# A change to a kernel

A Trainium2 kernel in raw Bass. Each change is traced through the code before it is run; then its result is given, and at the end why.

## The inputs

From the reference program:

~~~python
D_MODEL = 1024
BATCH = 1
SEQ = 512
DEPTH = 1
D_MIX = D_MODEL
ATT_WIDTH = D_MIX // 2
HGRN_WIDTH = D_MIX - ATT_WIDTH
ATT_HEADS = 4
ATT_VDIM = ATT_WIDTH // ATT_HEADS
ATT_QKDIM = ATT_VDIM // 2
HGRN_HEADS = 4
HGRN_VDIM = HGRN_WIDTH // HGRN_HEADS
HGRN_EXPAND = 128
HGRN_FDIM = HGRN_HEADS * HGRN_EXPAND
N_GROUPS = 4
EXPERTS_PER_GROUP = 8
TOP_K = 2
D_EXPERT = 512
ROPE_THETA = 10000.0
NORM_EPS = 1e-6
SUBLN_EPS = 1e-5
Q_BLOCK = 128
CHUNK = 64
IN_COLS = 3 * ATT_WIDTH + 3 * HGRN_FDIM + 2 * HGRN_WIDTH
kernel_name = 'hymba_diffattn_hgrn2_hmoe_encoder'
_drawn_inputs = setup_inputs
def setup_inputs(seed: int = 0) -> dict:
    key = jax.random.key(seed)
    ks = jax.random.split(key, 20)
    f32 = jnp.float32
    nrm = lambda k, shp, s: jax.random.normal(k, shp, f32) * s
    L, D, G, E, F = DEPTH, D_MODEL, N_GROUPS, EXPERTS_PER_GROUP, D_EXPERT
    return {
        'x': nrm(ks[0], (BATCH, SEQ, D), 1.0),
        'w_in': nrm(ks[1], (L, D, IN_COLS), D ** -0.5),
        'w_out': nrm(ks[2], (L, D_MIX, D), D_MIX ** -0.5),
        'g_mix': 1.0 + nrm(ks[3], (L, D), 0.02),
        'lam_params': nrm(ks[4], (L, 4, ATT_QKDIM), 0.1),
        'subln_g': 1.0 + nrm(ks[5], (L, ATT_VDIM), 0.02),
        'hgrn_gnorm_g': 1.0 + nrm(ks[6], (L, HGRN_VDIM), 0.02),
        'hgrn_lb': nrm(ks[7], (2, L + 1, HGRN_FDIM), 0.1),
        'g_ffn': 1.0 + nrm(ks[8], (L, D), 0.02),
        'w_gr': nrm(ks[9], (L, D, G), D ** -0.5),
        'b_gr': nrm(ks[10], (L, G), 0.01),
        'w_er': nrm(ks[11], (L, G, D, E), D ** -0.5),
        'b_er': nrm(ks[12], (L, G, E), 0.01),
        'w_gate': nrm(ks[13], (L, G, E, D, F), D ** -0.5),
        'w_up': nrm(ks[14], (L, G, E, D, F), D ** -0.5),
        'w_down': nrm(ks[15], (L, G, E, F, D), F ** -0.5),
        'g_final': 1.0 + nrm(ks[16], (D,), 0.02),
    }
def setup_inputs(seed=0):
    import zlib
    import numpy as np
    out = dict(_drawn_inputs(seed))
    spreads = {}
    factors = {'lam_params': 91.472,
     'subln_g': 8.564,
     'hgrn_gnorm_g': 12.247,
     'hgrn_lb': 6.718,
     'b_gr': 24.059,
     'b_er': 19.931,
     'g_final': 23.401,
     'g_ffn': 5.352}
    for name, (base, spread) in spreads.items():
        noise = np.random.default_rng([zlib.crc32(name.encode()), seed]).standard_normal(out[name].shape)
        drawn = base * np.exp(spread * noise) if base else spread * noise
        out[name] = __import__('jax').numpy.asarray(drawn.astype(out[name].dtype))
    for name, factor in factors.items():
        out[name] = (out[name] * factor).astype(out[name].dtype)
    return out
~~~

## The kernel

This version passes the check below. Parts that the changes do not touch are left out, as marked.

~~~python
from contextlib import ExitStack
import concourse.bass as bass
import numpy as np
from concourse import mybir
ALU = mybir.AluOpType
ACT = mybir.ActivationFunctionType
F32 = mybir.dt.float32
F32R = mybir.dt.float32r
I32 = mybir.dt.int32
X = mybir.AxisListType.X
P = 128
T = 512
D = 1024
NT = T // P
NK = D // P
H = 4
HD = 128
QD = 64
SLICES = 8
NG, NE, NX = 4, 8, 32
F = 512
NF = F // P
CAP = 64
MAXB = (2 * T - NX) // CAP + NX + 1
PREF = 2
TABW = MAXB + PREF
LEVELS = (64, 32, 16, 8, 4, 2)
NOPAIR = 1 << 20
SCALE = float(QD) ** -0.5
LAMBDA_INIT = 0.2
NEG = -3.0e38
def small_constants():
# ... lines 33 to 40 left out
    named = {
# ... lines 42 to 46 left out
        "ropes": np.concatenate([-sin, sin], -1).transpose(1, 0, 2).reshape(P, -1),
        "key4": every(np.arange(NG, 0, -1)),
        "key8": every(np.arange(NE, 0, -1)),
        "base": every(CAP * np.arange(NX)),
        "thr": every(CAP * np.arange(1, T // CAP)),
# ... lines 52 to 76 left out
def wait_apart(eng, held, n, *waits):
    waits = [(sem, v if isinstance(v, int) else eng.to_reg(v)) for sem, v in waits]
    eng.wait_ge(held, n)
    for sem, v in waits:
        eng.wait_ge(sem, v)
def encoder_block(nc, a, out):
    const_at = small_constants()[1]
    scratch_h = nc.dram_tensor("normed_rows", [T, D], F32, kind="Internal").ap()
    scratch_y = nc.dram_tensor("pair_rows", [2 * T, D], F32, kind="Internal").ap()
# ... lines 86 to 93 left out
    with ctx:
        KB = 1024
        base = (nc.sbuf_base + 31) // 32 * 32
        end = nc.sbuf_usable_end - base
        def region(start, stop):
            cursor = [start]
            def place(name, shape, dt=F32):
                size = 4 * int(np.prod(shape))
                at = cursor[0]
                cursor[0] += (size + 31) // 32 * 32
                assert cursor[0] <= stop, (name, cursor[0], stop)
                return nc.alloc_sbuf_tensor_at(name, [P, *shape], dt, offset=base + at)
            return place
        x_sb = region(0, 16 * KB)("x_sb", [NT, D])
        mixer_x = region(0, 16 * KB)
        decay = mixer_x("decay", [2, 8, P])
        ke = mixer_x("ke", [2, 7, P])
        hT = region(16 * KB, 32 * KB)("hT", [NK, T])
        WE = 3 * NK * F
        ring_at = region(32 * KB, 128 * KB)
        ring = [ring_at(f"ring{p}", [WE]) for p in range(2)]
        front0 = region(32 * KB, 80 * KB)
        sums_sb = front0("sums_sb", [2, 8, P], F32R)
        picks_sb = front0("picks_sb", [2, 8, P])
        probs = front0("probs", [2, 2, T])
        probsT = front0("probsT", [2, T])
        picked = front0("picked", [8, P])
        turned = front0("turned", [5, T])
        pairs_sb = front0("pairs_sb", [2, P])
        kend = front0("kend", [2, P])
        state = front0("state", [P])
        sums_raw = region(32 * KB, 40 * KB)("sums_raw", [2, 8, P])
        front1 = region(80 * KB, 128 * KB)
        w_sb = front1("w_sb", [NK * SLICES * P])
        qk = front1("qk", [NT, 2 * HD])
        vq = front1("vq", [NT, 2 * HD])
        ig = front1("ig", [NT, 2 * HD])
        lng = front1("lng", [NT, 2, P])
        lng_lo = region(124 * KB, 128 * KB)("lng_lo", [NT, 2, P], F32R)
        x_part = region(80 * KB + 4 * NK * SLICES * P, 128 * KB)("x_part", [NT - 1, D])
        y_pairs = region(32 * KB, 64 * KB)("y_pairs", [NT, 2, D])
        keep = region(128 * KB, end)
        cst = keep("cst", [sum(n for _, n in const_at.values())])
        counters = keep("counters", [2, P], F32R)
        g_ffn = keep("g_ffn_sb", [D])
        g_fin = keep("g_fin_sb", [D])
        cols = keep("cols", [NK + 2])
        lam = keep("lam", [8])
        stat = keep("stat", [64])
        br = keep("br", [NG + NX])
        tab_token = keep("tab_token", [TABW, 1], I32)
        tab_pair = keep("tab_pair", [TABW, 1], I32)
        tab_weight = keep("tab_weight", [TABW, 1])
        eid = keep("eid", [MAXB - NX + 1], I32)
        idx_g = keep("idx_g", [2, 1], I32)
        idx_s = keep("idx_s", [2, 1], I32)
        wslot = keep("wslot", [2, 1])
        done_flag = keep("done_flag", [8])
        shared = 128 * KB + sum(
            (4 * n + 31) // 32 * 32 for n in
            (sum(n for _, n in const_at.values()), 2 * P, D, D, NK + 2, 8, 64, NG + NX, TABW, TABW, TABW,
             MAXB - NX + 1, 2, 2, 2, 8))
        front2 = region(shared, end)
        catT = front2("catT", [2 * H, T])
        qe = front2("qe", [3, 8, P])
        x2_pad = front2("x2_pad", [KB])
        lb1 = x2_pad[:, :].rearrange("p (d n) -> p d n", d=2)
        sg = front2("sg", [NT, 4, P])
        lb = front2("lb", [2, H * HD])
        oa = front2("oa", [NT, P])
        oh = front2("oh", [NT, P])
        square = front2("square", [D])
        junk = square[:, 576:704]
        turn = square[:, 704:960].rearrange("p (m f) -> p m f", m=4)
        dec = front2("dec", [8])
        lng_hi = front2("lng_hi", [NT, 2, P], F32R)
        va_now = front2("va_now", [NT, P])
        hi_now = front2("hi_now", [NT, P])
        gate_now = front2("gate_now", [NT, P])
        route_at = region(shared + 32 * KB, end)
        x2 = region(shared + 16 * KB, shared + 32 * KB)("x2", [NT, D])
        moe = region(shared, shared + 32 * KB)
        xg = [moe(f"xg{p}", [D]) for p in range(2)]
        xT = [moe(f"xT{p}", [NK, CAP]) for p in range(2)]
        sl = [moe(f"sl{p}", [F]) for p in range(2)]
        hid = [moe(f"hid{p}", [F]) for p in range(2)]
        hidT = [moe(f"hidT{p}", [NF, CAP]) for p in range(2)]
        ysb = [moe(f"ysb{p}", [D]) for p in range(2)]
        wr = region(shared, shared + 16 * KB)
        logit = route_at("logit", [NT, NG + NX])
        r_a = route_at("r_a", [NT * NX])
        r_b = route_at("r_b", [NT * NX])
        r_c = route_at("r_c", [NT * NX])
        po = route_at("po", [2, NT, NX])
        member = route_at("member", [NT, NX], F32R)
        slot = route_at("slot", [NT, NX])
        wide = route_at("wide", [512])
        scan = [route_at(f"scan{n}", [16 + NX]) for n in range(2)]
        table_at = region(shared + 4 * KB, shared + 16 * KB)
        in_place = table_at("in_place", [2 * NT, P])
        values = table_at("values", [2 * NT, 3, TABW])
        lgT = route_at("lgT", [NT, P])
        rs = route_at("rs", [96])
        ps = ctx.enter_context(nc.psum_tensor("ps", [P, 8, 512], F32))
        def cc(name):
            o, n = const_at[name]
            return cst[:, o:o + n]
        ident, before, ones = cc("ident"), cc("before"), cc("ones")
        router = wr("router", [NK, NG + NX])
        extra_gate = region(16 * KB, 32 * KB)("extra_gate", [NK * F])
        extra_rest = region(shared + 32 * KB, end)("extra_rest", [2 * NK * F])
        def sem(name):
            return ctx.enter_context(nc.semaphore(name))
        first_in = sem("first_in")
        const_in = sem("const_in")
        x_in = [sem(f"x_in{j}") for j in range(NT)]
        x_again = sem("x_again")
        tables_in = sem("tables_in")
        w_landed = [sem(f"w_landed{n}") for n in range(2)]
        wout_in = [sem(f"wout_in{n}") for n in range(2)]
        router_in = sem("router_in")
        rows_out = sem("rows_out")
        gate_in = [sem(f"gate_in{p}") for p in range(2)]
        up_in = [sem(f"up_in{p}") for p in range(2)]
        down_in = [sem(f"down_in{p}") for p in range(2)]
        extra_in = [sem(f"extra_in{n}") for n in range(3)]
        gathered = [sem(f"gathered{p}") for p in range(2)]
        scattered = [sem(f"scattered{p}") for p in range(2)]
        y_in = [sem(f"y_in{j}") for j in range(NT)]
        stored = sem("stored")
        prep = sem("prep")
        lb_exp = sem("lb_exp")
        x_sq = sem("x_sq")
        x_rstd = sem("x_rstd")
        x_normed = sem("x_normed")
        x_turned = sem("x_turned")
        hT_ready = sem("hT_ready")
        head_done = sem("head_done")
        projected = sem("projected")
        p0_left = sem("p0_left")
        p1_left = sem("p1_left")
        roped = sem("roped")
        raised = sem("raised")
        gated = sem("gated")
        silued = sem("silued")
        logged = sem("logged")
        split = sem("split")
        taken = sem("taken")
        turned_ps = sem("turned_ps")
        turned_sb = sem("turned_sb")
        scored = sem("scored")
        att_steps = sem("att_steps")
        att_exp = sem("att_exp")
        probsT_ps = sem("probsT_ps")
        probsT_sb = sem("probsT_sb")
        att_pv = sem("att_pv")
        att_o = sem("att_o")
        sums_ps = sem("sums_ps")
        decayed = sem("decayed")
# ... lines 253 to 273 left out
        residual = sem("residual")
        f_sq = sem("f_sq")
        f_rstd = sem("f_rstd")
        f_normed = sem("f_normed")
# ... lines 278 to 310 left out
        N_FIRST, N_CONST = 2, 9
        FIRST = P + 8
        STEPS = 8
        chunk_of = lambda i: i if i < NT else 2 * NT - 1 - i
        s_before = lambda i: i - (i > NT - 1)
        LAST = (NT - 1, 2 * NT - 1)
        PARTS = (2, 2, 2, 2, 1, 1, 1, 1, 1, 1, 0, 0, 2)
        parts_of = [range(sum(PARTS[:s]), sum(PARTS[:s + 1])) for s in range(len(PARTS))]
        LAST_PARTS = (0, 2, 2, 2, 1, 1, 1, 1, 1, 1, 1, 1, 2)
        last_parts_of = [range(sum(LAST_PARTS[:s]), sum(LAST_PARTS[:s + 1])) for s in range(len(PARTS))]
        last_pieces_of = [[u // 2 for u in r if u % 2] for r in last_parts_of]
        EARLY = [k for k in range(2 * H) if k % H < H - 1]
        LATE = [k for k in range(2 * H) if k % H == H - 1]
        BEGUN = range(2, 6)
        part_x = lambda j: x_part[:, j, :] if j < NT - 1 else x2_pad[:, :]
        pieces_of = [[u // 2 for u in r if u % 2] for r in parts_of]
        gates_of = [[q for q in p if q >= NT] for p in [[]] + pieces_of]
        gates_of = gates_of[:-2] + [gates_of[-2] + gates_of[-1]]
        turns_of = [[q for q in p if q < NT] for p in pieces_of]
        @block.sync
        def _(sp):
            def load_x(j):
                sp.dma_start(x_sb[:, j, :], x_tiles[:, j, :]).then_inc(x_in[j], 16)
            load_x(0)
            sp.dma_start(cst[:, 0:FIRST], a["c_small"][:, 0:FIRST]).then_inc(first_in, 16)
            sp.dma_start(cols[:, 0:NK], a["g_mix"][0].rearrange("(k p) -> p k", p=P),
                         allow_slow_non_contiguous=True).then_inc(first_in, 16)
            def load_head(h, n):
                for k in range(NK):
                    at = (2 * k + n) * 4 * P
                    sp.dma_start(w_sb[:, at:at + 4 * P].rearrange("p (s c) -> p s c", s=4),
                                 w_in[k, :, 4 * n:4 * n + 4, h, :]).then_inc(w_landed[n], 16)
            load_head(0, 0)
            for j in range(1, NT):
                load_x(j)
            sp.dma_start(cst[:, FIRST:], a["c_small"][:, FIRST:]).then_inc(const_in, 16)
            sp.dma_start(cols[:, NK:NK + 1], a["subln_g"][0].rearrange("(p o) -> p o", o=1),
                         allow_slow_non_contiguous=True).then_inc(const_in, 16)
            sp.dma_start(cols[:, NK + 1:NK + 2], a["hgrn_gnorm_g"][0].rearrange("(p o) -> p o", o=1),
                         allow_slow_non_contiguous=True).then_inc(const_in, 16)
            sp.dma_start(square[:, 0:4 * QD], a["lam_params"].rearrange("l a b -> l (a b)").to_broadcast([P, 4 * QD])).then_inc(const_in, 16)
            for d in range(2):
                for r, to in ((0, lb[:, d, :]), (1, lb1[:, d, :])):
                    sp.dma_start(to, a["hgrn_lb"][d, r:r + 1, :].to_broadcast([P, H * HD])).then_inc(const_in, 16)
            sp.dma_start(br[:, 0:NG], a["b_gr"].to_broadcast([P, NG])).then_inc(const_in, 16)
            load_head(0, 1)
            for d in range(2):
                sp.dma_start(sums_raw[:, d, :, :], a["c_sums"][d]).then_inc(tables_in, 16)
                sp.dma_start(picks_sb[:, d, :, :], a["c_picks"][d]).then_inc(tables_in, 16)
            sp.dma_start(br[:, NG:], a["b_er"].rearrange("l g e -> l (g e)").to_broadcast([P, NX])).then_inc(tables_in, 16)
            sp.dma_start(g_ffn[:, :], a["g_ffn"].to_broadcast([P, D])).then_inc(tables_in, 16)
            sp.dma_start(g_fin[:, :], a["g_final"].rearrange("(o n) -> o n", o=1).to_broadcast([P, D])).then_inc(tables_in, 16)
            with sp.Fori(1, H) as h:
                for n in range(2):
                    sp.wait_ge(projected, h * 8 - 4 + 4 * n)
                    load_head(h, n)
            sp.wait_ge(projected, H * 8)
            for k in EARLY + LATE:
                sp.dma_start(w_sb[:, k * D:(k + 1) * D], w_out[:, k, :]).then_inc(wout_in[k in LATE], 16)
            sp.wait_ge(turned_ps, 5 * H - 3)
            sp.wait_ge(taken, 3 * H)
            for j in range(NT):
                sp.dma_start(part_x(j), x_tiles[:, j, :]).then_inc(x_again, 16)
            sp.wait_ge(head_done, H)
            sp.wait_ge(cat_a, H)
            def load_in(q, e, half):
                at = half * (NK // 2) * F
                sp.dma_start(ring[q][:, at:at + NK // 2 * F], w_gate[e][:, at:at + NK // 2 * F]).then_inc(gate_in[q], 16)
                sp.dma_start(ring[q][:, NK * F + at:NK * F + at + NK // 2 * F],
                             w_up[e][:, at:at + NK // 2 * F]).then_inc(up_in[q], 16)
            def load_down(q, e):
                sp.dma_start(ring[q][:, 2 * NK * F:], w_down[e]).then_inc(down_in[q], 16)
            for half in range(2):
                load_in(0, 0, half)
            load_down(0, 0)
            sp.wait_ge(mixed, 2 * NT)
            sp.dma_start(router[:, :, 0:NG], a["w_gr"][0].rearrange("(k p) g -> p k g", p=P)).then_inc(router_in, 16)
            for g in range(NG):
                sp.dma_start(router[:, :, NG + g * NE:NG + (g + 1) * NE],
                             a["w_er"][0, g].rearrange("(k p) e -> p k e", p=P)).then_inc(router_in, 16)
            for half in range(2):
                load_in(1, 1, half)
            sp.wait_ge(residual, NT)
            load_down(1, 1)
            for j in range(NT):
                sp.wait_ge(f_normed, j + 1)
                sp.dma_start(scratch_h[j * P:(j + 1) * P, :], x2[:, j, :]).then_inc(rows_out, 16)
            sp.wait_ge(logitsT_ps, NT)
            sp.dma_start(extra_gate[:, :], w_gate[2]).then_inc(extra_in[0], 16)
            sp.wait_ge(routed, 1)
            for p in range(2):
                sp.wait_ge(gathered[p], 16)
            sp.dma_start(extra_rest[:, 0:NK * F], w_up[2]).then_inc(extra_in[1], 16)
            sp.dma_start(extra_rest[:, NK * F:], w_down[2]).then_inc(extra_in[2], 16)
            def refill(q, e, done):
                sp.wait_ge(gate_up_half, done)
                load_in(q, e, 0)
                sp.wait_ge(gate_up, done)
                load_in(q, e, 1)
                sp.wait_ge(down_done, done)
                load_down(q, e)
            refill(0, 3, 1)
            refill(1, 4, 2)
            with sp.Fori(2, NX // 2 - 1) as t:
                refill(0, 2 * t + 1, 2 * t)
                refill(1, 2 * t + 2, 2 * t + 1)
            refill(0, NX - 1, NX - 2)
            more = sp.value_load(eid[0:1, MAXB - NX:MAXB - NX + 1], min_val=0, max_val=MAXB - NX)
            with sp.Fori(NX // 2, MAXB // 2) as t:
                for p in range(2):
                    with sp.If(2 * t + (p - NX) < more):
                        e = sp.value_load(eid[0:1, bass.ds(2 * t + (p - NX), 1)], min_val=0, max_val=NX - 1)
                        refill(1 - p, e, 2 * t + p - 1)
            sp.wait_ge(all_scattered, 1)
            pair_tiles = scratch_y.rearrange("(j p c) d -> p j c d", p=P, c=2)
            for j in range(NT):
                sp.dma_start(y_pairs[:, j, :, :], pair_tiles[:, j, :, :]).then_inc(y_in[j], 16)
            for j in range(NT):
                sp.wait_ge(l_out, j + 1)
                sp.dma_start(out_tiles[:, j, :], x_sb[:, j, :]).then_inc(stored, 16)
            sp.wait_ge(stored, NT * 16)
        @block.gpsimd
        def _(pool):
            def rsqrt(dst, src):
                return pool.tensor_tensor(dst, src, cc("power")[:, 0:dst.shape[-1]], ALU.pow)
            def rstd(h, squared, done, at, eps):
                total, mean, to = (stat[:, n + at:n + at + 4] for n in (12, 20, 28))
                wait_apart(pool, x_rstd, 2 * NT, (squared, h * NT + NT))
                pool.tensor_scalar(mean, total, 1.0 / HD, eps, ALU.mult, ALU.add).then_inc(done, 1)
                wait_apart(pool, x_rstd, 2 * NT, (done, h * 2 + 1))
                rsqrt(to, mean).then_inc(done, 1)
            pool.wait_ge(first_in, N_FIRST * 16)
            for j in range(NT):
                pool.wait_ge(x_sq, j + 1)
                pool.tensor_scalar(stat[:, 4 + j:5 + j], stat[:, j:j + 1], 1.0 / D, 1e-6, ALU.mult, ALU.add).then_inc(x_rstd, 1)
                pool.wait_ge(x_rstd, 2 * j + 1)
                rsqrt(stat[:, 8 + j:9 + j], stat[:, 4 + j:5 + j]).then_inc(x_rstd, 1)
            def silu_piece(g, q):
                j = q - NT
                pool.wait_ge(gated, g * 2 * NT + 2 * j + 1)
                pool.tensor_tensor(sg[:, j, 0, :], sg[:, j, 0, :], vq[:, j, P:], ALU.mult).then_inc(silued, 1)
                pool.tensor_tensor(sg[:, j, 3, :], sg[:, j, 3, :], ig[:, j, P:], ALU.mult).then_inc(silued, 1)
            for q in range(NT, 2 * NT):
                silu_piece(0, q)
            def head(h, ahead):
                wait_apart(pool, x_rstd, 2 * NT, (att_pv, h * NT), (p0_left, h * 2 * NT + 2 * NT))
                pool.tensor_copy(va_now[:, :, :], vq[:, :, 0:P]).then_inc(taken, 1)
                wait_apart(pool, x_rstd, 2 * NT, (chunk_ps, h * STEPS), (p1_left, h * 3 * NT + 3 * NT))
                pool.tensor_copy(hi_now[:, :, :], ig[:, :, 0:P]).then_inc(taken, 1)
                wait_apart(pool, x_rstd, 2 * NT, (rec_norm, h * 2), (silued, h * 2 * NT + 2 * NT))
                pool.tensor_copy(gate_now[:, :, :], sg[:, :, 3, :]).then_inc(taken, 1)
                pool.wait_ge(logged, h * 2 + 2)
                pool.tensor_tensor(lng_lo[:, :, :, :], lng[:, :, :, :], lng_hi[:, :, :, :].bitcast(F32),
                                   ALU.subtract).then_inc(split, 1)
                for i in range(STEPS):
# ... lines 466 to 485 left out
            for j in range(NT):
                pool.wait_ge(f_sq, j + 1)
                pool.tensor_scalar(stat[:, 40 + j:41 + j], stat[:, 36 + j:37 + j], 1.0 / D, 1e-6, ALU.mult, ALU.add).then_inc(f_rstd, 1)
                pool.wait_ge(f_rstd, 2 * j + 1)
                rsqrt(stat[:, 44 + j:45 + j], stat[:, 40 + j:41 + j]).then_inc(f_rstd, 1)
            pool.wait_ge(tabled, 3)
            pool.wait_ge(rows_out, NT * 16)
            def gather(b, p):
                pool.tensor_copy(idx_g[0:CAP, p, :], tab_token[0:CAP, b, :]).then_inc(idx_ready, 1)
                wait_apart(pool, tabled, 3, (idx_ready, b + 1))
                pool.indirect_dma_start(xg[p][0:CAP, :], None, scratch_h,
                                        bass.IndirectOffsetOnAxis(ap=idx_g[0:CAP, p, :], axis=0)).then_inc(gathered[p], 16)
# ... lines 498 to 527 left out
            def last_rstd(j):
                pool.wait_ge(l_sq, j + 1)
                pool.tensor_scalar(stat[:, 52 + j:53 + j], stat[:, 48 + j:49 + j], 1.0 / D, 1e-6, ALU.mult, ALU.add).then_inc(l_rstd, 1)
                pool.wait_ge(l_rstd, 2 * j + 1)
                rsqrt(stat[:, 56 + j:57 + j], stat[:, 52 + j:53 + j]).then_inc(l_rstd, 1)
            for j in range(NT):
                pool.wait_ge(y_in[j], 16)
# ... lines 535 to 538 left out
        R = {}
        @block.vector
        def _(dve):
            nb = lambda j: square[:, 512 + 2 * j:514 + 2 * j]
            al = lambda j: square[:, 528 + 2 * j:530 + 2 * j]
            rl = lambda j: square[:, 544 + 2 * j:546 + 2 * j]
            mx = square[:, 560:562]
            ratio = square[:, 562:563]
            for j in range(NT):
                for n in range(2):
# ... lines 549 to 583 left out
            def head(h, ahead):
                def leave_slot(s):
                    for q in turns_of[s] + gates_of[s] if ahead else ():
                        leave_piece(h + 1, q)
                    for q in () if ahead else last_pieces_of[s]:
                        xs = part_x(q // 2)[:, q % 2 * 512:(q % 2 + 1) * 512]
                        dve.wait_ge(x_again, NT * 16)
                        dve.wait_ge(mixed_part, q + 1)
                        dve.tensor_tensor(xs, xs, ps[:, q % 2, :], ALU.add).then_inc(part_added, 1)
# ... lines 593 to 610 left out
                for i in range(STEPS):
# ... lines 612 to 623 left out
                    if i == 3:
                        dve.wait_ge(att_o, h * NT + NT)
                        dve.wait_ge(att_rstd, h * 2 + 2)
                        dve.tensor_tensor(oa[:, :, :], oa[:, :, :], stat[:, 28:32].unsqueeze(2).to_broadcast([P, NT, P]),
                                          ALU.mult).then_inc(att_norm, 1)
                    if i < STEPS - 1:
# ... lines 630 to 634 left out
                dve.wait_ge(rec_sq, h * NT + NT)
                dve.tensor_tensor(oh[:, :, :], oh[:, :, :], gate_now[:, :, :], ALU.mult).then_inc(rec_norm, 1)
                dve.wait_ge(rec_norm, h * 2 + 1)
                dve.wait_ge(rec_rstd, h * 2 + 2)
                dve.tensor_tensor(oh[:, :, :], oh[:, :, :], stat[:, 32:36].unsqueeze(2).to_broadcast([P, NT, P]),
                                  ALU.mult).then_inc(rec_norm, 1)
                leave_slot(NT + STEPS)
            def leave_att(h, j):
                if j == 0:
                    dve.wait_ge(head_turned, h * 2)
                dve.wait_ge(att_pv, h * NT + j + 1)
                dve.tensor_scalar(oa[:, j, :], ps[:, 6 + j % 2, 0:P], rl(j)[:, 0:1], None, ALU.mult).then_inc(att_o, 1)
            def scale_q(h, i):
                d, c, b = i // NT, chunk_of(i), i % 2
                qT = turned[:, 2, c * P:(c + 1) * P]
                kT = turned[:, 3 + d, c * P:(c + 1) * P]
                if i >= 3:
                    dve.wait_ge(chunk_ps, h * STEPS + i - 2)
                dve.wait_ge(decayed, h * STEPS + i + 1)
                dve.tensor_tensor(qe[:, i % 3, 0:7, :], decay[:, b, 0:7, :], qT.unsqueeze(1).to_broadcast([P, 7, P]),
                                  ALU.mult).then_inc(q_scaled, 1)
                dve.scalar_tensor_tensor(qe[:, i % 3, 7, :], kT, 1.0, qT, ALU.subtract, ALU.mult,
                                         reverse0=True).then_inc(q_scaled, 1)
# ... lines 658 to 678 left out
            def norm_rows(j):
                dve.wait_ge(residual, j + 1)
                dve.wait_ge(f_rstd, 2 * j + 2)
                dve.scalar_tensor_tensor(x2[:, j, :], x_sb[:, j, :], stat[:, 44 + j:45 + j], g_ffn[:, :],
                                         ALU.mult, ALU.mult).then_inc(f_normed, 1)
            leave_piece(0, 0)
            leave_piece(0, 1)
            lp = square[:, 0:4 * QD].rearrange("p (a b c) -> p a b c", a=2, b=2)
            dve.tensor_tensor(square[:, 256:384].rearrange("p (a c) -> p a c", a=2), lp[:, :, 0, :], lp[:, :, 1, :],
                              ALU.mult).then_inc(prep, 1)
            dve.wait_ge(prep, 1)
            dve.tensor_reduce(lam[:, 0:2], square[:, 256:384].rearrange("p (a c) -> p a c", a=2), X, ALU.add).then_inc(prep, 1)
            dve.tensor_tensor(lb[:, :, :].rearrange("p a b -> p (a b)"), x2_pad[:, :],
                              lb[:, :, :].rearrange("p a b -> p (a b)"), ALU.subtract).then_inc(prep, 1)
            dve.wait_ge(lb_exp, 2)
            dve.tensor_scalar(lb[:, :, :], lb[:, :, :], 1.0, None, ALU.add).then_inc(prep, 1)
            dve.wait_ge(prep, 4)
            dve.reciprocal(lb[:, :, :], lb[:, :, :]).then_inc(prep, 1)
            dve.wait_ge(prep, 5)
            dve.tensor_scalar(lb[:, :, :], lb[:, :, :], -1.0, None, ALU.add).then_inc(prep, 1)
            dve.tensor_tensor(lam[:, 5:6], lam[:, 3:4], lam[:, 2:3], ALU.subtract).then_inc(prep, 1)
            dve.wait_ge(prep, 7)
            dve.tensor_scalar(lam[:, 4:5], lam[:, 5:6], -LAMBDA_INIT, None, ALU.add).then_inc(prep, 1)
            dve.tensor_scalar(cols[:, NK:NK + 1], cols[:, NK:NK + 1], 1.0 - LAMBDA_INIT, None, ALU.mult).then_inc(prep, 1)
            dve.wait_ge(prep, 9)
            for q in range(2, 2 * NT):
                leave_piece(0, q)
            dve.wait_ge(tables_in, 7 * 16)
            for n, matrix in enumerate((before, ones)):
                dve.tensor_copy(counters[:, n, :], matrix).then_inc(prep, 1)
            dve.tensor_copy(sums_sb[:, :, :, :], sums_raw[:, :, :, :]).then_inc(prep, 1)
            with dve.Fori(0, H - 1) as h:
                head(h, True)
            head(H - 1, False)
            for j in range(NT):
                dve.wait_ge(part_added, 2 * NT)
                dve.wait_ge(mixed, 2 * j + 2)
                dve.tensor_tensor(x_sb[:, j, :], part_x(j), ps[:, 2 * j:2 * j + 2, :].rearrange("p a b -> p (a b)"),
                                  ALU.add).then_inc(residual, 1)
                if j:
# ... lines 719 to 723 left out
            def step(ins, name=None):
                count[0] += 1
                ins.then_inc(route, 1)
                dve.wait_ge(route, count[0])
                if name:
                    assert R.setdefault(name, count[0]) == count[0], (name, count[0])
            bt = lambda ap, *s: ap.to_broadcast([P, *s])
            t4 = lambda ap: ap.unsqueeze(2)
            dve.wait_ge(logits_ps, NT)
            step(dve.tensor_tensor(logit[:, :, :], ps[:, 1:2 * NT:2, 0:NG + NX],
                                   bt(br[:, :].unsqueeze(1), NT, NG + NX), ALU.add))
            lg = logit[:, :, 0:NG]
            le_ = logit[:, :, NG:]
            gd = r_a[:, 0:NT * NG].rearrange("p (j g) -> p j g", j=NT)
            go = r_b[:, 0:NT * NG].rearrange("p (j g) -> p j g", j=NT)
            gmax, kmax, psum_g, m1, m2 = (rs[:, n:n + NT] for n in (0, 4, 8, 12, 24))
            dlt, x12, w1 = (rs[:, n:n + NT] for n in (16, 20, 36))
            pg = rs[:, 28:36]
            step(dve.tensor_reduce(gmax, lg, X, ALU.max))
            step(dve.tensor_tensor(gd, lg, bt(t4(gmax), NT, NG), ALU.subtract), "gdiff")
            def first_of(dst, src, top, key, n):
                step(dve.tensor_tensor(dst, src, bt(t4(top), NT, n), ALU.is_ge))
                step(dve.tensor_tensor(dst, dst, bt(cc(key).unsqueeze(1), NT, n), ALU.mult))
                step(dve.tensor_reduce(kmax, dst, X, ALU.max))
                step(dve.tensor_tensor(dst, dst, bt(t4(kmax), NT, n), ALU.is_ge))
            first_of(go, lg, gmax, "key4", NG)
            by_group = slot[:, :, :].rearrange("p j (g e) -> p j g e", g=NG)
            every_e = go.unsqueeze(3).to_broadcast([P, NT, NG, NE])
            step(dve.tensor_tensor(by_group, le_.rearrange("p j (g e) -> p j g e", g=NG), every_e, ALU.mult))
            es = r_c[:, 0:NT * NE].rearrange("p (j e) -> p j e", j=NT)
            step(dve.tensor_reduce(es, by_group.rearrange("p j g e -> p j e g"), X, ALU.add))
            step(dve.tensor_reduce(m1, es, X, ALU.max))
            o1 = r_b[:, 32:32 + NT * NE].rearrange("p (j e) -> p j e", j=NT)
            o2 = r_b[:, 64:64 + NT * NE].rearrange("p (j e) -> p j e", j=NT)
            first_of(o1, es, m1, "key8", NE)
            step(dve.scalar_tensor_tensor(es, o1, NEG, es, ALU.mult, ALU.add))
            step(dve.tensor_reduce(m2, es, X, ALU.max))
            first_of(o2, es, m2, "key8", NE)
            step(dve.tensor_tensor(dlt, m2, m1, ALU.subtract), "ediff")
            for c, o in ((0, o1), (1, o2)):
                step(dve.tensor_tensor(po[:, c, :, :].rearrange("p j (g e) -> p j g e", g=NG),
                                       o.unsqueeze(2).to_broadcast([P, NT, NG, NE]), every_e, ALU.mult))
            step(dve.tensor_tensor(member[:, :, :], po[:, 0, :, :], po[:, 1, :, :], ALU.add), "member")
            dve.wait_ge(route_exp, 2)
# ... lines 768 to 819 left out
            def expert(t, p, first):
                b = 2 * t + p
                dve.tensor_copy(wslot[CAP:P, p, :], tab_weight[CAP:P, b, :]).then_inc(w_ready, 1)
                dve.wait_ge(w_ready, b + 1)
                dve.wait_ge(silu_done, b + 1)
                dve.scalar_tensor_tensor(hid[p][CAP:P, :], ps[CAP:P, 2 + p, :], wslot[CAP:P, p, :], sl[p][CAP:P, :],
                                         ALU.mult, ALU.mult).then_inc(hid_done, 1)
                dve.wait_ge(down_done, b + 1)
                if not first:
                    dve.wait_ge(scattered[p], 16 * t)
                dve.tensor_copy(ysb[p][0:CAP, F:], ps[CAP:P, 6 + p, :]).then_inc(y_hi, 1)
# ... lines 831 to 841 left out
            def last_norm(j):
                dve.wait_ge(l_rstd, 2 * j + 2)
                dve.scalar_tensor_tensor(x_sb[:, j, :], x_sb[:, j, :], stat[:, 56 + j:57 + j], g_fin[:, :],
                                         ALU.mult, ALU.mult).then_inc(l_out, 1)
            for j in range(NT):
                dve.wait_ge(paired, j + 1)
                dve.tensor_tensor(x_sb[:, j, :], x_sb[:, j, :], y_pairs[:, j, 0, :], ALU.add).then_inc(summed, 1)
                if j:
                    last_norm(j - 1)
            last_norm(NT - 1)
        @block.scalar
        def _(act):
            for j in range(NT):
                act.wait_ge(x_in[j], 16)
                if j:
                    act.wait_ge(x_sq, j)
                act.activation(catT[:, 0:2, :].rearrange("p a b -> p (a b)"), x_sb[:, j, :], ACT.Square,
                               accum_out=stat[:, j:j + 1]).then_inc(x_sq, 1)
                act.wait_ge(x_rstd, 2 * j + 2)
                act.activation(x_sb[:, j, :], x_sb[:, j, :], ACT.Copy, scale=stat[:, 8 + j:9 + j]).then_inc(x_normed, 1)
            def leave_piece(g, q):
                n, j = q // NT, q % NT
# ... lines 864 to 881 left out
            def leave_turn(h, n):
                act.wait_ge(turned_ps, h * 5 + n + 1)
                act.activation(turned[:, n, :], ps[:, 4 + n % 4, :], ACT.Copy).then_inc(turned_sb, 1)
            def head(h, ahead):
                def leave_slot(s):
                    for q in pieces_of[s] if ahead else ():
                        leave_piece(h + 1, q)
                def nb(j, m):
                    return square[:, 512 + 2 * j + m:513 + 2 * j + m]
                def al(j, m):
                    return square[:, 528 + 2 * j + m:529 + 2 * j + m]
                for j in range(NT):
                    act.wait_ge(att_steps, h * 5 * NT + 5 * j + 2)
                    if j >= 2:
                        act.wait_ge(probsT_ps, h * NT + j - 1)
                    for m in range(2):
                        act.activation(probs[:, j % 2, m, :], ps[:, 2 + m, :], ACT.Exp,
                                       bias=nb(j, m), scale=SCALE,
                                       accum_out=al(j, m)).then_inc(att_exp, 1)
                    if j == 0:
                        for n in range(2, 5):
                            leave_turn(h, n)
                        for to in (lng[:, :, :, :], lng_hi[:, :, :, :]):
                            act.activation(to, sg[:, :, 1:3, :], ACT.Ln, bias=ones[:, 0:1], scale=-1.0).then_inc(logged, 1)
                    act.wait_ge(probsT_ps, h * NT + j + 1)
# ... lines 907 to 910 left out
                def decays(i):
                    act.wait_ge(sums_ps, h * STEPS + i + 1)
                    if i >= 2:
                        act.wait_ge(q_scaled, h * 2 * STEPS + 2 * (i - 1))
                        act.wait_ge(k_scaled, h * STEPS + i - 1)
                        act.wait_ge(dec_kept, h * STEPS + i - 1)
                    act.activation(decay[:, i % 2, :, :].rearrange("p a b -> p (a b)"),
                                   ps[:, 2:4, :].rearrange("p a b -> p (a b)"), ACT.Exp).then_inc(decayed, 1)
                def squares(o, c, at, squared):
                    act.activation(junk[:, :], o[:, c, :], ACT.Square, accum_out=stat[:, at + c:at + c + 1]).then_inc(squared, 1)
                def rec_squares(i):
                    act.wait_ge(chunk_o, h * STEPS + i + 1)
                    if i == NT:
                        act.wait_ge(att_sq, h * NT + NT)
                    else:
                        act.wait_ge(rec_sq, h * NT + i - NT)
                    squares(oh, chunk_of(i), 16, rec_sq)
# ... lines 928 to 932 left out
                    else:
                        act.wait_ge(att_sq, h * NT + j)
                    squares(oa, j, 12, att_sq)
                for i in range(STEPS):
                    if i + 1 < STEPS:
                        decays(i + 1)
                    if i > NT + 1:
                        rec_squares(i - 2)
                    act.wait_ge(kend_ps, h * STEPS + i + 1)
                    if i >= 2:
                        act.wait_ge(chunk_ps, h * STEPS + i - 1)
                    act.activation(kend[:, i % 2, :], ps[:, 6, 0:P], ACT.Copy).then_inc(kend_left, 1)
                    leave_slot(NT + i)
                rec_squares(STEPS - 2)
                at = (lambda o: slice(h + o, h + o + 1)) if isinstance(h, int) else (lambda o: bass.ds(h + o, 1))
                act.wait_ge(head_turned, h * 2 + 1)
                act.activation(catT[:, at(0), :].rearrange("p a t -> p (a t)"), ps[:, 6, :], ACT.Copy,
                               scale=cols[:, NK:NK + 1]).then_inc(cat_a, 1)
                rec_squares(STEPS - 1)
                if ahead:
                    leave_turn(h + 1, 0)
                    leave_turn(h + 1, 1)
                leave_slot(NT + STEPS)
                act.wait_ge(head_turned, h * 2 + 2)
                act.activation(catT[:, at(H), :].rearrange("p a t -> p (a t)"), ps[:, 7, :], ACT.Copy,
                               scale=cols[:, NK + 1:NK + 2]).then_inc(head_done, 1)
            leave_piece(0, 0)
            leave_piece(0, 1)
            act.wait_ge(prep, 3)
            act.activation(lam[:, 2:4], lam[:, 0:2], ACT.Exp).then_inc(lb_exp, 1)
            act.activation(lb[:, :, :], lb[:, :, :], ACT.Exp).then_inc(lb_exp, 1)
            for q in range(2, 2 * NT):
                leave_piece(0, q)
            leave_turn(0, 0)
            leave_turn(0, 1)
            with act.Fori(0, H - 1) as h:
                head(h, True)
            head(H - 1, False)
            def leave_normed(j):
                for n in range(2):
                    act.wait_ge(f_turned, 2 * j + n + 1)
                    act.activation(hT[:, 4 * n:4 * n + 4, j * P:(j + 1) * P],
                                   ps[:, 2 * j + n, :].rearrange("p (k t) -> p k t", k=4), ACT.Copy).then_inc(f_turned_sb, 1)
            def leave_logits(j):
                act.wait_ge(logitsT_ps, j + 1)
                act.activation(lgT[0:NG + NX, j, :], ps[0:NG + NX, 2 * j, 0:P], ACT.Copy).then_inc(logitsT_sb, 1)
            for j in range(NT):
                act.wait_ge(residual, j + 1)
                if j:
                    act.wait_ge(f_sq, j)
                act.activation(square[:, :], x_sb[:, j, :], ACT.Square, accum_out=stat[:, 36 + j:37 + j]).then_inc(f_sq, 1)
                if j:
                    leave_normed(j - 1)
                if j >= 2:
                    leave_logits(j - 2)
            leave_logits(NT - 2)
            leave_normed(NT - 1)
            leave_logits(NT - 1)
            act.wait_ge(route, R["gdiff"])
            act.activation(r_a[:, 0:NT * NG], r_a[:, 0:NT * NG], ACT.Exp).then_inc(route_exp, 1)
            act.wait_ge(route, R["ediff"])
            act.activation(rs[:, 20:24], rs[:, 16:20], ACT.Exp).then_inc(route_exp, 1)
            def leave_xT(b, p):
                act.wait_ge(xT_ps, b + 1)
                act.activation(xT[p][:, :, :].rearrange("p k s -> p (k s)"), ps[:, p, :], ACT.Copy).then_inc(xT_sb, 1)
            def expert(t, p, first):
                b = 2 * t + p
                act.wait_ge(gate_up, b + 1)
                act.activation(sl[p][CAP:P, :], ps[0:CAP, 2 + p, :], ACT.Silu).then_inc(silu_done, 1)
                leave_xT(b + 1, 1 - p)
                act.wait_ge(hidT_ps, b + 1)
                act.activation(hidT[p][:, :, :].rearrange("p k s -> p (k s)"), ps[:, 4 + p, 0:NF * CAP], ACT.Copy).then_inc(hidT_sb, 1)
                act.wait_ge(down_done, b + 1)
                if not first:
                    act.wait_ge(scattered[p], 16 * t)
                act.activation(ysb[p][0:CAP, 0:F], ps[0:CAP, 6 + p, :], ACT.Copy).then_inc(y_lo, 1)
            leave_xT(0, 0)
            for p in range(2):
                expert(0, p, True)
            with act.Fori(1, NX // 2) as t:
                for p in range(2):
                    expert(t, p, False)
            more = act.value_load(eid[0:1, MAXB - NX:MAXB - NX + 1], min_val=0, max_val=MAXB - NX)
            with act.Fori(NX // 2, MAXB // 2) as t:
                for p in range(2):
                    with act.If(2 * t + (p - NX) < more):
                        expert(t, p, False)
            for j in range(NT):
                act.wait_ge(summed, j + 1)
                if j:
                    act.wait_ge(l_sq, j)
                act.activation(ring[1][:, 0:D], x_sb[:, j, :], ACT.Square, accum_out=stat[:, 48 + j:49 + j]).then_inc(l_sq, 1)
        @block.tensor
        def _(pe):
            def turn_x(j):
                if j == 0:
                    pe.wait_ge(first_in, N_FIRST * 16)
                pe.wait_ge(x_normed, j + 1)
                for n in range(2):
                    for k in range(4):
                        at = (4 * n + k) * P
                        ins = pe.transpose(ps[:, 2 * j + n, k * P:(k + 1) * P], x_sb[:, j, at:at + P], ident)
                    ins.then_inc(x_turned, 1)
            def part(g, u):
# ... lines 1037 to 1055 left out
            def mix(q, bank, chunks, start, stop):
                for k in chunks:
                    at = k * D + q % 2 * 512
                    ins = pe.matmul(ps[:, bank, :], catT[:, k, q // 2 * P:(q // 2 + 1) * P], w_sb[:, at:at + 512],
                                    start=start and k == chunks[0], stop=stop and k == chunks[-1])
                return ins
            def turned_back(h, n):
                for j in range(NT):
                    src = qk[:, j, n * P:(n + 1) * P] if n < 2 else sg[:, j, n - 2, :]
                    ins = pe.transpose(ps[:, 4 + n % 4, j * P:(j + 1) * P], src, ident)
                ins.then_inc(turned_ps, 1)
            def turn_qk(h):
                pe.wait_ge(roped, h * 4 * NT + 4 * NT)
                turned_back(h, 0)
                turned_back(h, 1)
            def head(h, ahead):
# ... lines 1072 to 1085 left out
                def values(j):
                    pe.wait_ge(probsT_sb, h * NT + j + 1)
                    pe.wait_ge(taken, h * 3 + 1)
                    if j >= 2:
                        pe.wait_ge(att_o, h * NT + j - 1)
                    for c in range(NT):
                        ins = pe.matmul(ps[:, 6 + j % 2, 0:P], probsT[:, j % 2, c * P:(c + 1) * P], va_now[:, c, :],
                                        start=c == 0, stop=c == NT - 1)
                    ins.then_inc(att_pv, 1)
# ... lines 1095 to 1123 left out
                def decay_sums(i):
# ... lines 1125 to 1127 left out
                    else:
                        pe.wait_ge(att_exp, h * 2 * NT + 2 * NT)
                        pe.wait_ge(split, h + 1)
                        pe.wait_ge(prep, 12)
                    for n in range(2):
                        for lower, part_of in enumerate((lng_hi, lng_lo)):
# ... lines 1134 to 1137 left out
                def chunk(i):
# ... lines 1139 to 1148 left out
                    if i % NT:
                        pe.matmul(ps[:, 7, 0:P], qe[:, i % 3, 0, :], state[:, :], start=True, stop=False)
                    ins = pe.matmul(ps[:, 7, 0:P], pairs_sb[:, i % 2, :], hi_now[:, c, :], start=i % NT == 0, stop=True)
                    if i not in LAST:
                        ins = pe.matmul(ps[:, 7, P:2 * P], kend[:, i % 2, :], hi_now[:, c, :], start=True, stop=True)
                    ins.then_inc(chunk_ps, 1)
                decay_sums(0)
# ... lines 1156 to 1182 left out
                def turn_out(n, o):
                    for j in range(NT):
                        ins = pe.transpose(ps[:, 6 + n, j * P:(j + 1) * P], o[:, j, :], ident)
                    ins.then_inc(head_turned, 1)
# ... lines 1187 to 1216 left out
            def logits(j):
                pe.wait_ge(f_turned_sb, 2 * j + 2)
                for k in range(NK):
                    ins = pe.matmul(ps[0:NG + NX, 2 * j, 0:P], router[:, k, :], hT[:, k, j * P:(j + 1) * P],
                                    start=k == 0, stop=k == NK - 1)
                ins.then_inc(logitsT_ps, 1)
            def turn_logits(j):
                pe.wait_ge(logitsT_sb, j + 1)
                pe.transpose(ps[:, 2 * j + 1, 0:NG + NX], lgT[0:NG + NX, j, :], ident[0:NG + NX, 0:NG + NX]).then_inc(logits_ps, 1)
            for j in range(NT):
                pe.wait_ge(f_normed, j + 1)
# ... lines 1228 to 1232 left out
                if j == 1:
                    pe.wait_ge(router_in, (1 + NG) * 16)
                if j:
                    logits(j - 1)
# ... lines 1237 to 1250 left out
            def turn_rows(b, p, t):
                wait_apart(pe, ranked, 1, (gathered[p], 16 * t + 16))
                for k in range(NK):
                    ins = pe.transpose(ps[:, p, k * CAP:(k + 1) * CAP],
                                       xg[p][0:CAP, :].rearrange("s (f k) -> s k f", k=NK)[:, k, :], ident[0:CAP, 0:CAP])
                ins.then_inc(xT_ps, 1)
# ... lines 1257 to 1287 left out
            def in_ring(q, turn):
                return (tuple((ring[q], n * NK * F) for n in range(3)),
                        ((gate_in[q], 32 * turn), (up_in[q], 32 * turn), (down_in[q], 16 * turn)))
# ... lines 1291 to 1304 left out
_INS = ["x", "w_in", "w_out", "g_mix", "lam_params", "subln_g", "hgrn_gnorm_g", "hgrn_lb", "g_ffn",
        "w_gr", "b_gr", "w_er", "b_er", "w_gate", "w_up", "w_down", "g_final"]
def kernel(**inputs):
    import concourse.bacc as bacc
# ... lines 1309 to 1314 left out
    aps = {n: nc.dram_tensor(f"in_{n}", a.shape, mybir.dt.from_np(a.dtype), kind="ExternalInput").ap()
           for n, a in arrays.items()}
    out = nc.dram_tensor("out_0", (1, T, D), F32, kind="ExternalOutput").ap()
# ... lines 1318 to 1321 left out
~~~

## The check

Each version is built for the chip and then run in the instruction-level simulator with its race detector on. The run must end, and the outputs must be finite and agree with the reference within bounds. A version can fail by a data race, a semaphore race, a deadlock, NaN or inf, wrong values, a read of memory that it has not written, or a refusal by the build. The simulator fills memory that was never written with NaN and refuses most reads of bytes that still belong to an earlier tile.

## Change 1, to the kernel above

~~~diff
--- before.py
+++ after.py
@@ -167,9 +167,8 @@
         turn = square[:, 704:960].rearrange("p (m f) -> p m f", m=4)
         dec = front2("dec", [8])
         lng_hi = front2("lng_hi", [NT, 2, P], F32R)
-        va_now = front2("va_now", [NT, P])
-        hi_now = front2("hi_now", [NT, P])
-        gate_now = front2("gate_now", [NT, P])
+        now = front2("now", [3, NT, P])
+        va_now, hi_now, gate_now = (now[:, n, :, :] for n in range(3))
         route_at = region(shared + 32 * KB, end)
         x2 = region(shared + 16 * KB, shared + 32 * KB)("x2", [NT, D])
         moe = region(shared, shared + 32 * KB)
@@ -179,7 +178,6 @@
         hid = [moe(f"hid{p}", [F]) for p in range(2)]
         hidT = [moe(f"hidT{p}", [NF, CAP]) for p in range(2)]
         ysb = [moe(f"ysb{p}", [D]) for p in range(2)]
-        wr = region(shared, shared + 16 * KB)
         logit = route_at("logit", [NT, NG + NX])
         r_a = route_at("r_a", [NT * NX])
         r_b = route_at("r_b", [NT * NX])
@@ -189,7 +187,7 @@
         slot = route_at("slot", [NT, NX])
         wide = route_at("wide", [512])
         scan = [route_at(f"scan{n}", [16 + NX]) for n in range(2)]
-        table_at = region(shared + 4 * KB, shared + 16 * KB)
+        table_at = region(shared, shared + 16 * KB)
         in_place = table_at("in_place", [2 * NT, P])
         values = table_at("values", [2 * NT, 3, TABW])
         lgT = route_at("lgT", [NT, P])
@@ -199,7 +197,7 @@
             o, n = const_at[name]
             return cst[:, o:o + n]
         ident, before, ones = cc("ident"), cc("before"), cc("ones")
-        router = wr("router", [NK, NG + NX])
+        router = square[:, 0:NK * (NG + NX)].rearrange("p (k n) -> p k n", k=NK)
         extra_gate = region(16 * KB, 32 * KB)("extra_gate", [NK * F])
         extra_rest = region(shared + 32 * KB, end)("extra_rest", [2 * NK * F])
         def sem(name):
@@ -367,6 +365,11 @@
             sp.wait_ge(projected, H * 8)
             for k in EARLY + LATE:
                 sp.dma_start(w_sb[:, k * D:(k + 1) * D], w_out[:, k, :]).then_inc(wout_in[k in LATE], 16)
+            sp.wait_ge(prep, 12)
+            sp.dma_start(router[:, :, 0:NG], a["w_gr"][0].rearrange("(k p) g -> p k g", p=P)).then_inc(router_in, 16)
+            for g in range(NG):
+                sp.dma_start(router[:, :, NG + g * NE:NG + (g + 1) * NE],
+                             a["w_er"][0, g].rearrange("(k p) e -> p k e", p=P)).then_inc(router_in, 16)
             sp.wait_ge(turned_ps, 5 * H - 3)
             sp.wait_ge(taken, 3 * H)
             for j in range(NT):
@@ -384,10 +387,6 @@
                 load_in(0, 0, half)
             load_down(0, 0)
             sp.wait_ge(mixed, 2 * NT)
-            sp.dma_start(router[:, :, 0:NG], a["w_gr"][0].rearrange("(k p) g -> p k g", p=P)).then_inc(router_in, 16)
-            for g in range(NG):
-                sp.dma_start(router[:, :, NG + g * NE:NG + (g + 1) * NE],
-                             a["w_er"][0, g].rearrange("(k p) e -> p k e", p=P)).then_inc(router_in, 16)
             for half in range(2):
                 load_in(1, 1, half)
             sp.wait_ge(residual, NT)
@@ -980,7 +979,7 @@
                 act.wait_ge(residual, j + 1)
                 if j:
                     act.wait_ge(f_sq, j)
-                act.activation(square[:, :], x_sb[:, j, :], ACT.Square, accum_out=stat[:, 36 + j:37 + j]).then_inc(f_sq, 1)
+                act.activation(now[:, 0:2, :, :].rearrange("p a b c -> p (a b c)"), x_sb[:, j, :], ACT.Square, accum_out=stat[:, 36 + j:37 + j]).then_inc(f_sq, 1)
                 if j:
                     leave_normed(j - 1)
                 if j >= 2:
~~~

### Trace

1. The diff, in order.
 - `va_now`, `hi_now` and `gate_now` become slices of one tensor `now` [3, NT, P].
 - `wr` is dropped.
 - `table_at` starts at `shared` instead of `shared + 4 KB`, which moves `in_place` and `values` down by 4 KB.
 - `router` becomes a view of `square[:, 0:288]`, since NK*(NG+NX) = 8*36 = 288.
 - SP issues the five router DMAs after the w_out loads, behind a new `sp.wait_ge(prep, 12)`. The old five after `mixed` are removed.
 - ACT's Square of the residual rows writes `now[:, 0:2]` instead of `square`.

2. Layout of front2, relative to `shared`. catT takes 16384 B (0-16K), qe 12288 (16-28K), x2_pad 4096 (28-32K), sg 8192 (32-40K), lb 4096 (40-44K), and oa and oh 2048 each (44-48K). square takes 4096 (48-52K), dec 32, and lng_hi 4096 (52K+32 to 56K+32). Three tensors of 2048 B become one of 6144 B, a multiple of 32, so `now` covers 56K+32 to 62K+32 and the end does not move. The space limit is not affected.

3. Operands of `now`. `now[:, n, :, :]` is [P, NT, P], and the uses `va_now[:, c, :]` and `hi_now[:, c, :]` index it exactly as they indexed the tensors. The merged view `now[:, 0:2, :, :]` is contiguous, 2*4*128 = 1024 elements, equal to `x_sb[:, j, :]` with D = 1024. The partition stays in dim 0. An F32 SBUF output is legal for ScalarE.

4. Does any mixer line still use `square[:, 0:288]` when the router lands? Printed users:
 - lam_params DMA on 0:256, the product on 256:384 and its reduce
 - nb 512:520, al 528:536, rl 544:552, mx 560:562, ratio 562
 - junk 576:704 and turn 704:960

 Everything used per head begins at 512, and the router ends at 288. The low part belongs to the lambda preparation only.

5. Count `prep` on DVE. The lambda product makes 1, the reduce 2, the lb subtract 3, add 1.0 makes 4, reciprocal 5, add -1.0 makes 6, and the lam subtract 7. lam[4] and cols make 8 and 9, and the two counters plus sums_sb make 10, 11 and 12. Only the vector block increments it in the printed code. `prep >= 12` therefore includes the reduce that reads 256:384 and the product that reads 0:256. The lambda DMA was followed by that product, which must have had its data. ACT's Exp reads `lam`, not `square`. The first router write is ordered after every early access. Parts of leave_piece and head are left out, so a use of 0:288 there cannot be read from the page; the printed aliases show none.

6. Can the new wait stall SP? DVE reaches 12 after `tables_in >= 7*16`. SP issued those seven DMAs (four tables, br, g_ffn, g_fin) before the Fori over heads. PE's `decay_sums` also waits for prep 12, and SP has already passed `projected >= H*8`. No cycle forms.

7. Router loads and their reader. The increments remain 1 + NG = 5 DMAs, 80 in all. PE at j == 1 waits `(1 + NG) * 16` = 80, the full count, before `logits(0)`. By the Trainium skill's DMA page, the full increment means that the data has landed. Each destination has dim 0 as the partition, k step 36 and inner runs of 4 or 8 floats, the same as in the old tensor. Columns 0:4 and 4+8g for g = 0..3 cover 0:36, so nothing is left unwritten.

8. Is the router overwritten before logits(3)? ACT's old full-width Square would have written 0:1024 of `square` at j = 0, on top of the loaded router. The last hunk moves that output to `now`, which starts at 56K+32. route_at adds up to 576 + 3*512 + 1024 + 512 + 512 + 2048 + 2*192 + 2048 + 384 = 9024 B, from 32K to below 41K, clear of 48K. x2 covers 16-32K. `extra_rest` covers 32-64K and its second half lies on square, but SP issues it after `logitsT_ps >= NT`, `routed` and both `gathered`. The last reader of the router, logits(3), is the matmul group behind `logitsT_ps` = 4. No overwrite comes early.

9. Is va_now or hi_now still read when ACT writes `now[:, 0:2]`? ACT waits `residual >= 1`. DVE's residual 0 follows `mixed >= 2` and `part_added >= 2*NT`. Its mix matmuls need head H-1's catT, which follows `values(3)` and chunk 7 through oa, oh and `head_turned`. The tensor-engine page of the Trainium skill has MATMULs completing in program order, so the reads of both buffers are finished. Pool's copies of them come before those reads through `taken`, and there are no later ones. gate_now, the third slice, is not written. Between the trips j = 0..3, `f_sq >= j` separates the writes to one scratch.

10. `now` against extra_rest. `w_down[2]` fills 48-64K, including the Square output. It waits `routed`, which follows all logits, hence f_normed, f_rstd and f_sq = 4. Ordered.

11. Table buffers. in_place is 8*128*4 = 4096 B, now 0-4K. MAXB = 992//64 + 33 = 48 and TABW = 50, so values is 8*3*50*4 = 4800 B, now 4096 to 8896. Below them lie catT chunks 0 to 4, which the mix read last, before residual. Their writes are in the left-out routing lines of DVE, after `logits_ps >= NT`. The old router bytes at 0-1152 are no longer in use, so 0-4K is free.

12. MoE buffers over the new tables. xg0 is 0-4K, xg1 4-8K, xT0 8-10K. Formerly in_place lay under xg1; now it lies under xg0, and values lies under xg1 and the first 704 B of xT0. Pool waits `tabled >= 3` before the first gather, so both gathers follow the three table evacuations. xT0 is written by ACT after `xT_ps`, which follows `gathered[0]`. The table matmuls are not printed, but three completed tables imply that their operands were read.

13. Removed block. `sp.wait_ge(mixed, 2 * NT)` stays in place and still guards load_in(1, ...), whose ring bytes overlap w_sb. None of the later SP waits is on `router_in`.

14. Weighing. No printed access breaks. The riskiest new access is the early router DMA into `square[:, 0:288]` during the last head. It is closed by `sp.wait_ge(prep, 12)`, by the aliases that start at 512, and by the Square moved to `now`. The remaining doubt is an unseen use of the low half of `square`. The forecast is that the version passes.

Verdict before the run: it passes the check (chance of passing: 88 in 100).

### Result

The version passed the check.

## Why change 1 passed

A near version failed with a data race:

~~~text
RaceCondition: Single-core race (core 0)
WRITE(ring1_54) without proper synchronization with prior op WRITE(lng_69) which is Activation instruction #291, but this WRITE is only synchronized with Activation instructions through #288. The current op is SDMA packets on HWDGE queue of SP (qSPDynamicHW) engines 0,1,2,3,4,5,6,7,8,9,10,11,12,13,14,15 (#112 on engine 0).
Prior Instruction I-2407 : ACT Activation wait:S[f_sq]>=2 out=[dt.float32@lng_69_set:[[1024, 128], [1, 1024]], dt.float32@stat_79_set+38:[[64, 128], [1, 1]]] in=[dt.float32@x_sb_49_set+2048:[[4096, 128], [1, 1024]], 0, 1, 0] func=ActivationFunctionType.Square  update:S[f_sq]++1
[cut]
~~~

From that version to this one:

~~~diff
--- before.py
+++ after.py
@@ -168,7 +168,6 @@
         dec = front2("dec", [8])
         lng_hi = front2("lng_hi", [NT, 2, P], F32R)
-        va_now = front2("va_now", [NT, P])
-        hi_now = front2("hi_now", [NT, P])
-        gate_now = front2("gate_now", [NT, P])
+        now = front2("now", [3, NT, P])
+        va_now, hi_now, gate_now = (now[:, n, :, :] for n in range(3))
         route_at = region(shared + 32 * KB, end)
         x2 = region(shared + 16 * KB, shared + 32 * KB)("x2", [NT, D])
@@ -981,5 +980,5 @@
                 if j:
                     act.wait_ge(f_sq, j)
-                act.activation(lng[:, :, :, :].rearrange("p a b c -> p (a b c)"), x_sb[:, j, :], ACT.Square, accum_out=stat[:, 36 + j:37 + j]).then_inc(f_sq, 1)
+                act.activation(now[:, 0:2, :, :].rearrange("p a b c -> p (a b c)"), x_sb[:, j, :], ACT.Square, accum_out=stat[:, 36 + j:37 + j]).then_inc(f_sq, 1)
                 if j:
                     leave_normed(j - 1)
~~~

The weak place is the scratch output of ACT's Square. It had to leave `square`, because `router` now sits in `square[:, 0:288]` and is loaded before the residual rows are squared.

The near version sent it to `lng`. That tensor is 4 KB at 124-128 KB, inside `ring[1]` (80-128 KB), in the part that `load_down(1, 1)` fills from 112 KB. The last wait of SP before that load is `sp.wait_ge(residual, NT)`, and none of its earlier waits is on `f_sq` or anything after it. The Square itself waits on `residual`, so the fourth residual does not show that the Squares have ended. The message names this pair: the Activation with `wait:S[f_sq]>=2` reading `x_sb_49_set+2048`, which is j = 2, writes `lng_69`, and SP's write to `ring1_54` is ordered only through Activation #288, not #291.

This version writes `now[:, 0:2, :, :]`, above `shared` (56K+32 to 60K+32), outside both rings. The old readers of `va_now` and `hi_now` ended before `residual`, since `mixed` depends on the last head's output. The later load over those bytes, `extra_rest[:, NK * F:]`, waits `sp.wait_ge(routed, 1)`, after all the Squares. The router load is held by `sp.wait_ge(prep, 12)`.

The rule, from the code and the message: a scratch write needs an order against every later load of its bytes.

On a chip. No chip run of this version is shown, and a pass in the simulator leaves that open.

The trace in hindsight. The forecast was right. Steps 2, 9 and 10 decide it: `now` spans 56K+32 to 62K+32, its old readers have ended, and `w_down[2]` comes after f_sq = 4. Recounted: prep reaches 12, the router takes 288 columns and 80 increments, route_at sums to 9024 B, and values ends at 8896. The trace did not set `now` against the ring explicitly, though its offsets place it outside. Step 5 assumed that the lambda product had its data, which rests on a left-out wait. Step 4 could not see all of leave_piece and head, and steps 11 and 12 rested on unprinted table lines. The passed run settles those doubts for the checker.

To carry over. When a throwaway activation output moves to another buffer, list every tensor and later DMA load that covers those bytes, and check that each load waits on that activation's own completion or on something after it. A wait on the activation's input, such as `residual` here, does not order it.
